# A change to a kernel

A Trainium2 kernel in raw Bass. Each change is traced through the code before it is run; then its result is given, and at the end why.

## The inputs

From the reference program:

~~~python
D_MODEL = 1024
BATCH = 1
SEQ = 512
DEPTH = 1
DEC_BATCH = 1
DEC_SEQ = 32
PAST_LEN = 512
CHUNK = 64
GDN_HEADS = 8
GDN_DK = 128
GDN_DV = 128
GDN_DIM = GDN_HEADS * GDN_DK
GDN_VDIM = GDN_HEADS * GDN_DV
QKV_DIM = 2 * GDN_DIM + GDN_VDIM
CONV_W = 4
LRU_WIDTH = D_MODEL
LRU_BLOCKS = 8
LRU_BW = LRU_WIDTH // LRU_BLOCKS
LRU_C = 8.0
V_END = QKV_DIM
Z_END = V_END + GDN_VDIM
B_END = Z_END + GDN_HEADS
A_END = B_END + GDN_HEADS
LX_END = A_END + LRU_WIDTH
IN_DIM = LX_END + LRU_WIDTH
MIX_DIM = GDN_VDIM + LRU_WIDTH
N_EXPERTS = 64
TOP_K = 8
N_GROUPS = 8
TOPK_GROUPS = 4
EXPERT_FF = 256
SHARED_FF = 256
ROUTED_SCALE = 2.5
MOE_BLOCK = 128
DN_ALPHA = (2.0 * DEPTH) ** 0.25
DN_BETA = (8.0 * DEPTH) ** -0.25
LN_EPS = 1e-5
RMS_EPS = 1e-6
kernel_name = 'hybrid_gdn_rglru_moe_stream_step'
~~~

The reference program's inputs, by name, type and shape:

~~~text
x_prompt: float32 [1, 512, 1024]
x_sample: float32 [1, 32, 1024]
state_gdn_conv: float32 [1, 1, 3, 3072]
state_gdn: float32 [1, 1, 8, 128, 128]
state_lru_conv: float32 [1, 1, 3, 1024]
state_lru: float32 [1, 1, 1024]
w_in: float32 [1, 1024, 6160]
gdn_conv_w: float32 [1, 4, 3072]
gdn_a_log: float32 [1, 8]
gdn_dt_bias: float32 [1, 8]
gdn_norm_w: float32 [1, 128]
lru_conv_w: float32 [1, 4, 1024]
lru_conv_b: float32 [1, 1024]
lru_wa: float32 [1, 8, 128, 128]
lru_ba: float32 [1, 1024]
lru_wx: float32 [1, 8, 128, 128]
lru_bx: float32 [1, 1024]
lru_lambda: float32 [1, 1024]
w_out: float32 [1, 2048, 1024]
ln1_g: float32 [1, 1024]
ln1_b: float32 [1, 1024]
router_w: float32 [1, 1024, 64]
router_bias: float32 [1, 64]
exp_w_gate: float32 [1, 64, 1024, 256]
exp_w_up: float32 [1, 64, 1024, 256]
exp_w_down: float32 [1, 64, 256, 1024]
sh_w_gate: float32 [1, 1024, 256]
sh_w_up: float32 [1, 1024, 256]
sh_w_down: float32 [1, 256, 1024]
ln2_g: float32 [1, 1024]
ln2_b: float32 [1, 1024]
~~~

## The kernel

This version passes the check below. Parts that the changes do not touch are left out, as marked.

~~~python
import functools
from contextlib import ExitStack
import numpy as np
import concourse.bass as bass
from concourse import mybir
F32 = mybir.dt.float32
BF16 = mybir.dt.bfloat16
I32 = mybir.dt.int32
U32 = mybir.dt.uint32
F32R = mybir.dt.float32r
ALU = mybir.AluOpType
ACT = mybir.ActivationFunctionType
AX = mybir.AxisListType
P = 128
D = 1024
# ... lines 16 to 18 left out
DC = D // P
TILES = SEQ // P
QKV = 3 * D
CONV = 4
NQ = QKV // P
NCH = 6 * D // P
# ... lines 25 to 27 left out
TW = S0 + DEC + 1
HALF = TW // 2
RW = TW + GAP
NE = 64
TOPK = 8
# ... lines 33 to 35 left out
FF = 256
FC = FF // P
T = SEQ + DEC
# ... lines 39 to 63 left out
    def __init__(self, engine, sem, base=0):
        self.engine, self.sem, self.n, self.base = engine, sem, 0, base
# ... lines 66 to 97 left out
class Memory:
    def __init__(self, nc, ctx):
        self.nc, self.ctx = nc, ctx
# ... lines 101 to 104 left out
        self.passed = ctx.enter_context(nc.semaphore("waits_passed"))
        self.ids = self.sbuf(ctx, "slot_ids", NE * 4, U32)
        self.cleared = ctx.enter_context(nc.semaphore("table_cleared"))
        self.bank = [ctx.enter_context(nc.psum_tensor(f"bank{i}", [P, 512], F32)) for i in range(8)]
    def sbuf(self, ctx, name, words, dt=F32):
        return ctx.enter_context(self.nc.sbuf_tensor(name, [P, words], dt))
    def mixed_rows(self, ctx):
        self.zt = self.sbuf(ctx, "zt", DC * TW)
        self.lru = self.sbuf(ctx, "lru", DC * TW)
    def delta_inputs(self, ctx):
        self.qkv = self.sbuf(ctx, "qkv", NQ * TW)
        self.decay = self.sbuf(ctx, "decay", 8 * (TILES + 1) * H)
    def shared_weights(self, ctx):
        self.wide = self.sbuf(ctx, "wide", 2 * DC * D)
        self.last_down = self.sbuf(ctx, "last_down", FC * D)
        self.w_gu = [self.carve(self.wide, i * W_GU, W_GU) for i in range(RAW)]
        self.w_dn = [self.carve(tile, at, FC, D) for tile, at in
# ... lines 122 to 127 stand in the diff
        n = int(np.prod(dims))
        view = tile[:, at:at + n]
        if len(dims) > 1:
            names = [f"d{i}" for i in range(len(dims))]
            view = view.rearrange(f"p ({' '.join(names)}) -> p {' '.join(names)}", **dict(zip(names, dims)))
        return view
def projection_stage(nc, mem, dram):
    with ExitStack() as ctx:
        def sem(name):
            return ctx.enter_context(nc.semaphore(name))
        C, PR = mem.consts, mem.params
        carve = mem.carve
        def take(name, *dims, dt=F32):
            return carve(mem.sbuf(ctx, name, int(np.prod(dims)), dt), 0, *dims)
        w_raw = [take(f"w_raw{i}", DC, P) for i in range(2)]
        w_hi = [take(f"w_hi{i}", DC, P, dt=F32R) for i in range(2)]
        w_lo = [take(f"w_lo{i}", DC, P, dt=F32R) for i in range(2)]
# ... lines 145 to 151 left out
        x_t, mult = zt, zt
        lru = carve(mem.lru, 0, DC, TW)
# ... lines 154 to 158 left out
        small = ctx.enter_context(nc.sbuf_tensor("small", [P, 640], F32))
# ... lines 160 to 167 left out
        tails = ctx.enter_context(nc.sbuf_tensor("tails", [P, 32, 2 * GAP], F32))
# ... lines 169 to 172 left out
        s_whi, s_wlo = sem("w_hi_ready"), sem("w_lo_ready")
# ... lines 174 to 184 left out
        s_out = sem("outputs_stored")
        s_empty = sem("empty_entries_ready")
        spent = range(s_const.num, s_empty.num + 1)
        empty = mem.ids[:, :].bitcast(F32).rearrange("p (e c) -> p e c", c=4)
        block = ctx.enter_context(nc.Block())
        @block.sync
        def _(sp):
            def load(m, i, first=False):
                if not first:
                    sp.wait_ge(s_wlo, m - 1)
# ... lines 195 to 199 left out
            for half in range(2):
                ks = slice(4 * half, 4 * half + 4)
                sp.dma_start(x_t[:, ks, :], dram["x_t"][:, ks, :]).then_inc(s_x[half], 16)
# ... lines 203 to 210 left out
            for chunk in range(TILES + 1):
                sp.dma_start(table[chunk], mem.ids[:, :]).then_inc(mem.cleared, 16)
# ... lines 213 to 216 left out
            sp.dma_start(dram["lru_last"], last_h).then_inc(s_out, 16)
            sp.wait_ge(s_conv, 32)
            sp.dma_start(dram["tails"], tails[:, :, :]).then_inc(s_out, 16)
            sp.wait_ge(s_out, 32)
# ... lines 221 to 224 left out
        def project(pe, n, j, first=False):
            pe.wait_ge(s_wlo, n + 1)
            if not first:
                pe.wait_ge(s_psum, n - 1)
            wh, wl = w_hi[j % 2], w_lo[j % 2]
# ... lines 230 to 241 left out
        def project_ba(pe):
            pe.wait_ge(s_wba, 16)
            for k in range(DC):
                if k % 4 == 0:
                    pe.wait_ge(s_x[k // 4], 16)
                for half in range(2):
                    last = nc.tensor.matmul(mem.bank[4 + half][0:2 * H, 0:HALF], w_ba[:, k, :],
                                            x_t[:, k, half * HALF:(half + 1) * HALF],
# ... lines 250 to 293 left out
        def _(act):
            def split(m):
                if m < NCH:
                    act.wait_ge(s_win[m % 2], (m // 2 + 1) * 16)
                    nc.scalar.activation(w_hi[m % 2], w_raw[m % 2], ACT.Copy).then_inc(s_whi, 1)
            def evacuate(n):
# ... lines 300 to 303 left out
                two_halves(n, halves(raw[m % 4][:, GAP:RW]), ACT.Copy).then_inc(s_psum, 1)
            def gate(b):
                act.wait_ge(s_gate, b + 1)
                for m, out in enumerate((t_r, t_i)):
                    for half, part in enumerate(halves(out[:, b, :])):
                        last = nc.scalar.activation(part, mem.bank[4 + 2 * m + half][:, 0:HALF], ACT.Tanh,
                                                    bias=gate_half[:, m * DC + b:m * DC + b + 1], scale=0.5)
                last.then_inc(s_gateread, 1)
                act.wait_ge(s_gateread, b + 1)
                nc.scalar.activation(mult[:, b, :], t_r[:, b, :], ACT.Tanh, bias=c_neg[:, b:b + 1],
                                     scale=c_neg[:, b:b + 1])
                nc.scalar.activation(t_r[:, b, :], t_r[:, b, :], ACT.Exp, bias=c_lru[:, b:b + 1],
                                     scale=c_lru[:, b:b + 1]).then_inc(s_a, 1)
# ... lines 317 to 320 left out
            def root(b):
                act.wait_ge(s_mult2, b + 1)
                nc.scalar.activation(mult[:, b, :], mult[:, b, :], ACT.Sqrt, scale=0.25).then_inc(s_mult, 1)
            def gelu(b):
                act.wait_ge(s_psum, 8 + b + 1)
                nc.scalar.activation(lru[:, b, :], lru[:, b, :], ACT.Gelu_apprx_tanh).then_inc(s_gelu, 1)
# ... lines 327 to 329 left out
            split(0)
            for k in range(DC):
                act.wait_ge(s_x[k // 4], 16)
                nc.scalar.activation(x_hi[:, k, :], x_t[:, k, :], ACT.Copy).then_inc(s_xhi, 1)
            split(1)
            act.wait_ge(s_soft_e, 1)
            nc.scalar.activation(soft_w, soft_w, ACT.Exp, scale=-1.0)
            nc.scalar.activation(nexp_a, PR("a_log"), ACT.Exp)
            nc.scalar.activation(beta, ba[:, :, 0:H], ACT.Tanh, scale=0.5).then_inc(s_exp, 1)
            for n in range(8):
                evacuate(n)
                split(n + 2)
                if n == 2:
                    act.wait_ge(s_gs, 1)
                    flat = [v.rearrange("p t h -> p (t h)") for v in (gsum, gneg, eg, egl, gtot)]
                    nc.scalar.activation(flat[0], mem.bank[5][:, 0:n_d], ACT.Copy)
                    nc.scalar.activation(flat[1], mem.bank[5][:, 0:n_d], ACT.Copy, scale=-1.0)
                    nc.scalar.activation(flat[2], mem.bank[5][:, 0:n_d], ACT.Exp)
                    nc.scalar.activation(flat[4], mem.bank[6][:, 0:n_d], ACT.Copy)
# ... lines 349 to 354 left out
            for n in range(8, 16):
                act.wait_ge(s_proj, n + 1)
                two_halves(n, halves(lru[:, n - 8, :]), ACT.Copy).then_inc(s_psum, 1)
                split(n + 2)
# ... lines 359 to 367 left out
            for n in range(16, 40):
                evacuate(n)
                split(n + 2)
# ... lines 371 to 378 left out
            for j in range(8):
                act.wait_ge(s_proj, 40 + j + 1)
                two_halves(j, halves(zt[:, j, :]), ACT.Silu).then_inc(s_psum, 1)
                split(42 + j)
        @block.vector
        def _(dve):
            steps = Steps(dve, s_v)
            def split(m):
                if m < NCH:
                    dve.wait_ge(s_whi, m + 1)
                    nc.vector.tensor_tensor(w_lo[m % 2], w_raw[m % 2], w_hi[m % 2], ALU.subtract).then_inc(s_wlo, 1)
            def convolve(n):
                m = n if n < 8 else n - 8
                r, acc = raw[m % 4], conv[m % 2]
                weight = PR("conv_w", 32, CONV)
# ... lines 394 to 400 left out
                steps.done(nc.vector.tensor_scalar(acc, r[:, 0:TW], weight[:, m, 0:1], PR("conv_b")[:, m:m + 1],
                                                   ALU.mult, ALU.add))
                split(n + 2)
                for k in range(1, CONV):
                    steps.wait()
                    last = nc.vector.scalar_tensor_tensor(xc[:, m, :] if m < 8 and k == CONV - 1 else acc,
                                                          r[:, k:k + TW], weight[:, m, k:k + 1], acc, ALU.mult, ALU.add)
# ... lines 408 to 426 left out
            def lru_output(b):
                dve.wait_ge(s_gelu, b + 1)
                dve.wait_ge(s_lru, b + 1)
                nc.vector.tensor_tensor(lru[:, b, :], lru[:, b, :], mult[:, b, :], ALU.mult).then_inc(s_lru_out, 1)
# ... lines 431 to 433 left out
            split(0)
            for k in range(DC):
                dve.wait_ge(s_xhi, k + 1)
                nc.vector.tensor_tensor(x_lo[:, k, :], x_t[:, k, :], x_hi[:, k, :], ALU.subtract).then_inc(s_xlo, 1)
            split(1)
# ... lines 439 to 476 left out
            for n in range(8, 16):
                split(n + 2)
# ... lines 479 to 493 left out
            for n in range(40, NCH):
                split(n + 2)
# ... lines 496 to 498 left out
def delta_rule_stage(nc, mem, dram, spent):
    with ExitStack() as ctx:
        def sem(name):
            return ctx.enter_context(nc.semaphore(name))
        C, PR = mem.consts, mem.params
        carve = mem.carve
# ... lines 505 to 516 left out
        small = ctx.enter_context(nc.sbuf_tensor("factors", [P, 256], F32))
# ... lines 518 to 522 left out
        ident_b = ctx.enter_context(nc.sbuf_tensor("ident_bf16", [P, P], BF16))
        future_b = ctx.enter_context(nc.sbuf_tensor("future_bf16", [P, 4 * P], BF16))
# ... lines 525 to 538 left out
        s_out = sem("states_stored")
        spent_here = range(s_state.num, s_out.num + 1)
        block = ctx.enter_context(nc.Block())
        groups = [(g, slice(4 * g, 4 * g + 4)) for g in range(2)]
        def in_bank(b, rows, width):
            return mem.bank[b][0:rows, :].rearrange("p (h i) -> p h i", h=4)[:, :, 0:width]
# ... lines 545 to 549 left out
        def _(sp):
            sp.dma_start(state[1], dram["state"]).then_inc(s_state, 16)
            sp.wait_ge(s_s, 2 * TILES)
            sp.dma_start(dram["states"][0], state[0]).then_inc(s_out, 16)
            sp.wait_ge(s_s, 2 * TILES + 2)
            sp.dma_start(dram["states"][1], state[1]).then_inc(s_out, 16)
            sp.wait_ge(s_out, 32)
        tiles = token_tiles()
        @block.tensor
        def _(pe):
# ... lines 560 to 627 left out
            def on_state(t, which, done, read=None):
# ... lines 629 to 632 left out
                elif t:
# ... lines 634 to 714 left out
        def _(act):
# ... lines 716 to 724 left out
            def v_and_k(t):
                w = tiles[t][2]
                for g, hs in groups:
                    act.wait_ge(s_vt, 2 * t + g + 1)
                    for h in range(4):
                        last = nc.scalar.activation(v_beta[t % 2][0:w, 4 * g + h, :], in_bank(g, w, P)[:, h, :], ACT.Copy,
                                                    scale=beta[0:w, t, 4 * g + h:4 * g + h + 1])
                    last.then_inc(s_vb, 1)
                act.wait_ge(s_norm, t + 1)
                for g, hs in groups:
                    act.wait_ge(s_kt, 2 * t + g + 1)
                    for h in range(4):
                        last = nc.scalar.activation(k_dec[t % 2][0:w, 4 * g + h, :], in_bank(2 + g, w, P)[:, h, :],
                                                    ACT.Copy, scale=kd_f[t % 2][0:w, 4 * g + h:4 * g + h + 1])
# ... lines 739 to 749 left out
            def from_state(t):
                w = tiles[t][2]
                for g, hs in groups:
# ... lines 753 to 755 left out
                    nc.scalar.activation(new[0:w, hs, :], in_bank(6 + g, w, P), ACT.Copy).then_inc(s_vns, 1)
                for g, hs in groups:
# ... lines 758 to 760 left out
                    for h in range(4):
                        last = nc.scalar.activation(o_state[0:w, 4 * g + h, :], in_bank(6 + g, w, P)[:, h, :], ACT.Copy,
                                                    scale=qs_f[t % 2][0:w, 4 * g + h:4 * g + h + 1])
# ... lines 764 to 830 left out
        def _(dve):
# ... lines 832 to 884 left out
            def join(t, level):
# ... lines 886 to 894 left out
                for g, hs in groups:
                    if not level:
                        dve.wait_ge(s_p, inverse_steps(t, level, g))
                        nc.vector.tensor_tensor(x_inv[0:w, hs, 0:w], eye, joined[0:w, hs, 0:w], ALU.subtract)
                    dve.wait_ge(s_px, inverse_steps(t, level, g))
                    if 0 < level < levels - 1:
                        nc.vector.tensor_tensor(x_inv[0:w, hs, 0:w], x_inv[0:w, hs, 0:w], in_bank(g, w, w),
                                                ALU.subtract)
                    nc.vector.tensor_tensor(xt[0:w, hs, 0:w], xt[0:w, hs, 0:w] if level else eye,
                                            in_bank(2 + g, w, w), ALU.subtract).then_inc(s_x, 1)
# ... lines 905 to 945 left out
            nc.vector.tensor_tensor(egd, gtot, gsum, ALU.subtract).then_inc(s_setup, 1)
# ... lines 947 to 957 left out
                if t and levels < 6:
                    o_factor(t - 1)
                if t:
                    gate(t - 1)
            t = TILES
            k_state_read(t)
            for part in (output, update):
                for g in range(2):
                    part(t, g)
            for part in (o_mean_square, o_factor, gate):
                part(t)
    return spent_here
W_GU = DC * 2 * FF
# ... lines 971 to 976 stand in the diff
    i = b % RAW
    expert = dram["w_exp"][b]
    sp.dma_start(mem.w_gu[i], expert[:, 0:W_GU]).then_inc(mem.gu_loaded[i], 16)
    sp.dma_start(mem.w_dn[i], expert[:, W_GU:W_EXP].rearrange("p (c n) -> p c n", c=FC)).then_inc(mem.dn_loaded[i], 16)
def read_tokens(pool, dram, into, index):
    return pool.indirect_dma_start(out=into, out_offset=None, in_=dram["h1"],
                                   in_offset=bass.IndirectOffsetOnAxis(ap=index, axis=0),
                                   bounds_check=T - 1, oob_is_err=False)
class Routing:
    def __init__(self, mem):
        at = 0
        def take(*dims):
            nonlocal at
# ... lines 990 to 993 left out
        self.ids = mem.carve(mem.ids, 0, NE, 4)
# ... lines 995 to 999 left out
def layer_norm(nc, steps, x, stats, gain, bias):
# ... lines 1001 to 1004 left out
    steps.done(nc.vector.scalar_tensor_tensor(x, x, stats[:, 12:13], gain, ALU.subtract, ALU.mult))
# ... lines 1006 to 1009 left out
def mixing_stage(nc, mem, dram, route, spent):
    with ExitStack() as ctx:
        def sem(name):
            return ctx.enter_context(nc.semaphore(name))
        C, PR = mem.consts, mem.params
        carve = mem.carve
        zt = carve(mem.zt, 0, DC, TW)
        lru = carve(mem.lru, 0, DC, TW)
        w_out = carve(mem.wide, 0, 2 * DC, D)
# ... lines 1019 to 1026 left out
        w_gu, w_dn, w_router, ln = take(DC, 2 * FF), take(FC, D), take(DC, NE), take(2, D)
        h1 = [take(D) for _ in range(TILES + 1)]
# ... lines 1029 to 1032 left out
        group_i, top_i = take(8).bitcast(U32), take(8).bitcast(U32)
        group_eq, group_on, penalty, top_v, total = take(NG, TOPG), take(NG), take(NG), take(8), take(2)
        expert, weight, rank = take(TOPK), take(TOPK), take(TOPK)
        hot, hot_s = take(TOPK, NE), take(TOPK, NE)
        entry_f = take(TILES + 1, TOPK, 4)
        entry = entry_f.bitcast(U32)
        dest = take(TILES + 1, TOPK).bitcast(U32)
        assert at <= n_work
        before_b, ones_b = (ctx.enter_context(nc.sbuf_tensor(n, [P, P], BF16)) for n in ("before_bf16", "ones_bf16"))
        s_w = [sem(f"w_out_loaded_{i}") for i in range(4)]
        s_sh, s_ln = sem("shared_loaded"), sem("norm_loaded")
        s_x = [sem(f"x_loaded_{t}") for t in range(TILES + 1)]
        s_mix, s_x1, s_h1, s_ht, s_htr = sem("mixed"), sem("mix_read"), sem("h1_ready"), sem("h1_transposed"), sem("h1_t_ready")
        s_scored, s_sc, s_gu, s_g, s_hid = (sem("scores_ready"), sem("scores_read"), sem("shared_up"),
# ... lines 1047 to 1053 stand in the diff
        block = ctx.enter_context(nc.Block())
        tiles = token_tiles()
        def pair(t):
            return (0, 6)[t % 2]
        @block.sync
        def _(sp):
            def load_x(t):
                w = tiles[t][2]
                sp.dma_start(h1[t][0:w], dram["x_rows"][P * t:P * t + w, :]).then_inc(s_x[t], 16)
            for i, (a, b) in enumerate(zip(W_OUT_PARTS, W_OUT_PARTS[1:])):
                sp.dma_start(w_out[:, a:b, :], dram["w_out"][:, a:b, :]).then_inc(s_w[i], 16)
            load_x(0)
            sp.dma_start(ln, dram["norms"][:, 0:2, :]).then_inc(s_ln, 16)
            sp.dma_start(w_router, dram["w_router"]).then_inc(s_sh, 16)
            load_x(1)
            n_gu = DC * 2 * FF
            sp.dma_start(w_gu, dram["w_sh"][:, 0:n_gu].rearrange("p (k n) -> p k n", k=DC)).then_inc(s_sh, 16)
            sp.dma_start(w_dn, dram["w_sh"][:, n_gu:].rearrange("p (k n) -> p k n", k=FC)).then_inc(s_sh, 16)
            for t in range(2, TILES + 1):
                load_x(t)
            for t, _, w, _, _ in tiles:
                sp.wait_ge(s_h1, t + 1)
                sp.dma_start(dram["h1"][P * t:P * t + w, :], h1[t][0:w]).then_inc(s_h1out[t], 16)
            sp.wait_ge(s_mix, TILES + 1)
            for b in range(RAW):
# ... lines 1079 to 1086 stand in the diff
                _, at, w, _, _ = tiles[t]
                if t >= 2 and chunks[0] == 0:
                    pe.wait_ge(s_x1, t - 1)
                for f in chunks:
                    if t == 0 and f in W_OUT_PARTS:
                        pe.wait_ge(s_w[W_OUT_PARTS.index(f)], 16)
                    half = (zt if f < DC else lru)[:, f % DC, at:at + w]
                    for n in range(2):
                        last = nc.tensor.matmul(mem.bank[pair(t) + n][0:w, :], half, w_out[:, f, 512 * n:512 * n + 512],
                                                start=(f == 0), stop=(f == 2 * DC - 1))
                if chunks[-1] == 2 * DC - 1:
                    last.then_inc(s_mix, 1)
            def score(t):
                w = tiles[t][2]
# ... lines 1101 to 1103 left out
                for k in range(DC):
                    last = nc.tensor.transpose(mem.bank[2 + k // 4][:, P * (k % 4):P * (k % 4) + w],
                                               h1[t][0:w, P * k:P * k + P], C("ident")[0:w, 0:w])
# ... lines 1107 to 1122 left out
            def shared_up(t):
# ... lines 1124 to 1126 left out
                for k in range(DC):
                    last = nc.tensor.matmul(mem.bank[5][0:w, :], h1_t[t % TILES][:, k, 0:w], w_gu[:, k, :],
# ... lines 1129 to 1178 left out
        def _(act):
            def scored(t):
# ... lines 1181 to 1184 left out
                for i in range(2):
                    last = nc.scalar.activation(h1_t[t % TILES][:, 4 * i:4 * i + 4, 0:w],
                                                mem.bank[2 + i][:, :].rearrange("p (k i) -> p k i", k=4)[:, :, 0:w],
                                                ACT.Copy)
# ... lines 1189 to 1192 left out
                nc.scalar.activation(scores[0:w], mem.bank[4][0:w, 0:NE], ACT.Tanh, scale=0.5).then_inc(s_sc, 1)
# ... lines 1194 to 1203 left out
            for t, _, w, _, _ in tiles:
# ... lines 1205 to 1207 left out
                nc.scalar.activation(hidden_t[:, :, 0:w], mem.bank[2][:, 0:FC * P]
                                     .rearrange("p (c i) -> p c i", c=FC)[:, :, 0:w], ACT.Copy).then_inc(s_hdr, 1)
# ... lines 1210 to 1212 left out
        def _(dve):
            steps = Steps(dve, s_v)
            nc.vector.tensor_copy(before_b[:, :], C("before"))
# ... lines 1216 to 1218 left out
            def choose(t):
# ... lines 1220 to 1252 left out
                steps.link(nc.vector.tensor_reduce(weight[0:w], hot_s[0:w], AX.X, ALU.add))
                steps.link(nc.vector.tensor_reduce(total[0:w, 0:1], weight[0:w], AX.X, ALU.add))
                steps.link(nc.vector.reciprocal(total[0:w, 1:2], total[0:w, 0:1]))
                steps.link(nc.vector.tensor_scalar(entry_f[0:w, t, :, 2], weight[0:w], total[0:w, 1:2],
# ... lines 1257 to 1266 left out
            def normalise(t):
# ... lines 1268 to 1270 left out
                for n in range(2):
                    half = h1[t][0:w, 512 * n:512 * n + 512]
# ... lines 1273 to 1276 left out
                layer_norm(nc, steps, h1[t][0:w], stats[0:w], ln[0:w, 0, :], ln[0:w, 1, :]).then_inc(s_h1, 1)
# ... lines 1278 to 1283 left out
            def add_shared(t):
# ... lines 1285 to 1287 left out
                for n in range(2):
                    half = h1[t][0:w, 512 * n:512 * n + 512]
# ... lines 1290 to 1292 left out
            def list_extra():
# ... lines 1294 to 1302 left out
                steps.link(nc.vector.tensor_tensor(r.first, r.upto, r.n, ALU.subtract))
# ... lines 1304 to 1309 left out
                steps.link(nc.vector.scalar_tensor_tensor(r.extra_col[:, 1:2], C("row"), 1.0, r.extra_col[:, 1:2],
                                                          ALU.add, ALU.subtract))
# ... lines 1312 to 1333 left out
        def _(pool):
# ... lines 1335 to 1344 left out
            pool.dma_start(mem.ids[:, :], dram["slots"].rearrange("(c p e) w -> c p (e w)", p=P, e=NE)[0])\
# ... lines 1346 to 1350 left out
            for b in range(ROWS):
                read_tokens(pool, dram, mem.rows[b], route.ids[:, b, 0:1]).then_inc(mem.rows_gathered[b], 16)
def expert_stage(nc, mem, dram, route):
    with ExitStack() as ctx:
        def sem(name):
            return ctx.enter_context(nc.semaphore(name))
        C = mem.consts
        carve = mem.carve
        def take(name, *dims, dt=F32):
            return carve(mem.sbuf(ctx, name, int(np.prod(dims)), dt), 0, *dims)
        w_gu, w_dn = mem.w_gu, mem.w_dn
        w_hi = [take(f"gate_up_hi{i}", W_GU, dt=F32R) for i in range(2)]
        w_lo = [take(f"gate_up_lo{i}", W_GU, dt=F32R) for i in range(2)]
        x_hi = [take(f"rows_hi{i}", DC, P, dt=F32R) for i in range(2)]
        x_lo = [take(f"rows_lo{i}", DC, P, dt=F32R) for i in range(2)]
# ... lines 1366 to 1373 stand in the diff
        extra_weight = extra_ids[:, 2:3].bitcast(F32)
        s_gu_w, s_dn_w = mem.gu_loaded, mem.dn_loaded
        s_whi, s_wlo = sem("weights_hi_ready"), sem("weights_lo_ready")
        s_rows = mem.rows_gathered
        s_xt, s_xhi, s_xlo = sem("row_halves_transposed"), sem("row_halves_hi_ready"), sem("row_halves_lo_ready")
# ... lines 1379 to 1385 stand in the diff
                                               sem("extra_hidden_transposed"), sem("extra_hidden_t_ready"))
        s_xdn, s_xy0, s_xy1, s_xout = (sem("extra_down_ready"), sem("extra_y_left_ready"), sem("extra_y_right_ready"),
                                       sem("extra_y_stored"))
        block = ctx.enter_context(nc.Block())
        def extra_blocks(engine, body):
            n = engine.value_load(route.n_extra[0:1, 0:1], min_val=0, max_val=EXTRA)
            with engine.If(n > 0):
                with engine.Fori(0, EXTRA) as i:
                    with engine.If(i < n):
                        body(i)
                    engine.nop()
# ... lines 1397 to 1414 stand in the diff
                sp.wait_ge(s_xfree, i + 1)
                sp.sem_inc(mem.passed, 1)
                table = dram["slots"].rearrange("(c p e) w -> c p e w", p=P, e=NE)
                sp.dma_start(extra_ids[:, :], table[bass.ds(c, 1), :, bass.ds(e, 1), :].rearrange("c p e w -> (c p e) w"))\
                    .then_inc(s_xload, 16)
                expert = dram["w_exp"][bass.ds(e, 1)].rearrange("e p n -> (e p) n")
                sp.dma_start(w_gu[0], expert[:, 0:W_GU]).then_inc(s_xload, 16)
                sp.dma_start(w_dn[0], expert[:, W_GU:W_EXP].rearrange("p (c n) -> p c n", c=FC)).then_inc(s_xload, 16)
            extra_blocks(sp, extra)
        @block.gpsimd
        def _(pool):
            def write_rows(source, index):
                return pool.indirect_dma_start(out=dram["expert_rows"],
                                               out_offset=bass.IndirectOffsetOnAxis(ap=index, axis=0),
                                               in_=source, in_offset=None, bounds_check=T * TOPK - 1, oob_is_err=False)
            def gather(b):
                if b >= NE:
                    return
                pool.wait_ge(s_xt, 2 * (b - ROWS) + 2)
                read_tokens(pool, dram, rows[b % ROWS], ids[:, b, 0:1]).then_inc(s_rows[b % ROWS], 16)
# ... lines 1435 to 1448 stand in the diff
                pool.sem_inc(mem.passed, 1)
                read_tokens(pool, dram, rows[0], extra_ids[:, 0:1]).then_inc(s_xrows, 16)
                pool.wait_ge(s_xy0, i + 1)
                pool.sem_inc(mem.passed, 1)
                pool.wait_ge(s_xy1, i + 1)
                pool.sem_inc(mem.passed, 1)
                write_rows(y[0], extra_ids[:, 1:2]).then_inc(s_xout, 16)
                pool.wait_ge(s_xout, i * 16 + 16)
                pool.sem_inc(s_xfree, 1)
            extra_blocks(pool, extra)
        @block.tensor
        def _(pe):
            def transpose_rows(b):
                if b == NE:
                    return
                pe.wait_ge(s_rows[b % ROWS], 16 * (b // ROWS + 1))
                if b:
                    pe.wait_ge(s_xlo, 2 * b)
                for h in range(2):
                    for k in range(4):
                        at = P * (4 * h + k)
                        last = nc.tensor.transpose(mem.bank[h][:, P * k:P * k + P], rows[b % ROWS][:, at:at + P], C("ident"))
                    last.then_inc(s_xt, 1)
            def up(b):
                i = b % 2
                out = mem.bank[2 + i][:, :]
                pe.wait_ge(s_xlo, 2 * b + 2)
# ... lines 1476 to 1483 stand in the diff
                    last = nc.tensor.matmul(out, x_lo[i][:, k, :], w_hi[i][:, at], start=False, stop=(k == DC - 1))
                last.then_inc(s_gu, 1)
            def transpose_hidden(b):
                pe.wait_ge(s_hid, b + 1)
                if b:
                    pe.wait_ge(s_hdr, b)
                for c in range(FC):
                    last = nc.tensor.transpose(mem.bank[6][:, P * c:P * c + P], hidden[:, P * c:P * c + P], C("ident"))
                last.then_inc(s_hdt, 1)
            def down(b):
                pe.wait_ge(s_hdr, b + 1)
                pe.wait_ge(s_dn_w[b % RAW], 16 * (b // RAW + 1))
                for n, (read, done) in enumerate(((s_y0, s_dn0), (s_y1, s_dn1))):
                    if b:
                        pe.wait_ge(read, b)
                    for c in range(FC):
                        last = nc.tensor.matmul(mem.bank[4 + n][:, :], hidden_t[:, c, :],
                                                w_dn[b % RAW][:, c, 512 * n:512 * n + 512],
# ... lines 1502 to 1511 left out
            def extra(i):
                pe.wait_ge(s_xrows, i * 16 + 16)
                pe.sem_inc(mem.passed, 1)
                for h in range(2):
                    for k in range(4):
                        at = P * (4 * h + k)
                        last = nc.tensor.transpose(mem.bank[h][:, P * k:P * k + P], rows[0][:, at:at + P], C("ident"))
# ... lines 1519 to 1521 left out
                for k in range(DC):
                    last = nc.tensor.matmul(mem.bank[2][:, :], x_t[:, k, :], w_gu[0][:, 512 * k:512 * k + 512],
# ... lines 1524 to 1539 left out
        def _(act):
            def split(b, u):
                if b >= NE:
                    return
                if u == 0:
                    act.wait_ge(s_gu_w[b % RAW], 16 * (b // RAW + 1))
                    if b >= 2:
                        act.wait_ge(s_gu, b - 1)
                nc.scalar.activation(half(w_hi[b % 2], u), half(w_gu[b % RAW], u), ACT.Copy).then_inc(s_whi, 1)
            def read_rows(b):
                if b >= NE:
                    return
                if b >= 2:
                    act.wait_ge(s_gu, b - 1)
                for h in range(2):
                    act.wait_ge(s_xt, 2 * b + h + 1)
                    nc.scalar.activation(x_hi[b % 2][:, 4 * h:4 * h + 4, :], in_fours(mem.bank[h]), ACT.Copy)\
# ... lines 1557 to 1571 stand in the diff
                    act.wait_ge(s_hid, b)
                nc.scalar.activation(act_g, mem.bank[2 + b % 2][:, 0:FF], ACT.Silu).then_inc(s_g, 1)
                read_rows(b + 1)
                split(b + 2, 0)
                if b:
                    write_y(b - 1)
                split(b + 2, 1)
            write_y(NE - 1)
            def extra(i):
                act.wait_ge(s_xrt, i + 1)
                act.sem_inc(mem.passed, 1)
                for h in range(2):
                    last = nc.scalar.activation(x_t[:, 4 * h:4 * h + 4, :], in_fours(mem.bank[h]), ACT.Copy)
                last.then_inc(s_xtr, 1)
                act.wait_ge(s_xgu, i + 1)
                act.sem_inc(mem.passed, 1)
                nc.scalar.activation(act_g, mem.bank[2][:, 0:FF], ACT.Silu).then_inc(s_xg, 1)
                act.wait_ge(s_xdn, i + 1)
                act.sem_inc(mem.passed, 1)
                nc.scalar.activation(y[0][:, 0:512], mem.bank[4][:, :], ACT.Copy, scale=extra_weight).then_inc(s_xy0, 1)
            extra_blocks(act, extra)
        @block.vector
        def _(dve):
# ... lines 1595 to 1601 stand in the diff
                if b >= NE:
                    return
                for h in range(2):
                    dve.wait_ge(s_xhi, 2 * b + h + 1)
                    at = slice(4 * h, 4 * h + 4)
                    nc.vector.tensor_tensor(x_lo[b % 2][:, at, :], in_fours(mem.bank[h]), x_hi[b % 2][:, at, :],
# ... lines 1608 to 1622 stand in the diff
                    dve.wait_ge(s_hdt, b)
                nc.vector.tensor_tensor(hidden, act_g, mem.bank[2 + b % 2][:, FF:2 * FF], ALU.mult).then_inc(s_hid, 1)
                split_rows(b + 1)
                split(b + 2, 0)
                if b:
                    write_y(b - 1)
                dve.wait_ge(s_hdt, b + 1)
                if b:
                    dve.wait_ge(s_dn1, b)
                nc.vector.tensor_copy(hidden_t, mem.bank[6][:, 0:FC * P].rearrange("p (c i) -> p c i", c=FC))\
                    .then_inc(s_hdr, 1)
                split(b + 2, 1)
            write_y(NE - 1)
            def extra(i):
# ... lines 1637 to 1645 left out
                nc.vector.tensor_scalar(y[0][:, 512:D], mem.bank[5][:, :], extra_weight, None, ALU.mult).then_inc(s_xy1, 1)
            extra_blocks(dve, extra)
def combine_stage(nc, mem, dram, route):
    with ExitStack() as ctx:
        def sem(name):
            return ctx.enter_context(nc.semaphore(name))
# ... lines 1652 to 1654 left out
        got = [take(f"expert_rows{i}", TOPK, D) for i in range(2)]
        acc = [take(f"sum{i}", D) for i in range(2)]
        out = [take(f"out{i}", D) for i in range(2)]
        ln = take("norm", 2, D)
# ... lines 1659 to 1665 left out
        s_out = [sem("y_stored_0"), sem("y_stored_1")]
        block = ctx.enter_context(nc.Block())
# ... lines 1668 to 1671 left out
        def _(sp):
            def load(t):
                w = tiles[t][2]
                def rows(part):
# ... lines 1676 to 1679 left out
                rows(0)
                if t >= 2:
                    sp.wait_ge(s_gain, t - 1)
                sp.dma_start(acc[t % 2][0:w], dram["residual"][P * t:P * t + w, :]).then_inc(s_acc[t % 2], 16)
                rows(1)
# ... lines 1685 to 1687 left out
            for t, _, w, _, _ in tiles:
# ... lines 1689 to 1691 left out
                sp.dma_start(dram["y"][P * t:P * t + w, :], out[t % 2][0:w]).then_inc(s_out[t % 2], 16)
            sp.wait_ge(s_out[0], 48)
            sp.wait_ge(s_out[1], 32)
# ... lines 1695 to 1707 left out
        def finish(act, t):
# ... lines 1709 to 1713 left out
            nc.scalar.activation(acc[t % 2][0:w], acc[t % 2][0:w], ACT.Identity, bias=st[:, 18:19],
                                 scale=st[:, 15:16]).then_inc(s_norm, 1)
# ... lines 1716 to 1720 left out
        def _(pool):
            pool.wait_ge(s_ln, 16)
            for t, _, w, _, _ in tiles:
                i = t % 2
                pool.wait_ge(s_norm, t + 1)
                if t >= 2:
                    pool.wait_ge(s_out[i], 16 * (t // 2))
# ... lines 1728 to 1759 left out
def build(nc, dram):
    with ExitStack() as ctx:
        dram = dict(dram, h1=nc.dram_tensor("h1_rows", (T, D), F32, kind="Internal").ap(),
                    residual=nc.dram_tensor("residual_rows", (T, D), F32, kind="Internal").ap(),
                    slots=nc.dram_tensor("slot_table", (RANKS * NE, 4), U32, kind="Internal").ap(),
                    expert_rows=nc.dram_tensor("expert_rows", (T * TOPK, D), F32, kind="Internal").ap())
        mem = Memory(nc, ctx)
# ... lines 1767 to 1801 left out
def kernel(**inputs):
# ... lines 1803 to 1807 left out
    def rows(a):
        return np.broadcast_to(a.reshape(1, -1), (P, a.size))
    both = np.concatenate([x["x_prompt"][0], x["x_sample"][0]])
    x_t = np.zeros((P, DC, TW), np.float32)
    x_t[:, :, :SEQ] = feature_major(both[:SEQ], DC)
    x_t[:, :, S0:S0 + DEC] = feature_major(both[SEQ:], DC)
    w = x["w_in"][0]
    v_end, z_end = QKV, QKV + D
    lx, ly = z_end + 2 * H, z_end + 2 * H + D
    order = np.concatenate([w[:, lx:lx + D], w[:, ly:ly + D], w[:, :v_end], w[:, v_end:z_end]], 1)
# ... lines 1818 to 1822 left out
    params = np.concatenate([
# ... lines 1824 to 1827 left out
        rows(x["gdn_dt_bias"][0]), rows(x["gdn_a_log"][0]), x["gdn_norm_w"][0].reshape(P, 1),
        rows(x["router_bias"][0]),
    ], 1)
    gates = np.concatenate([x["lru_wa"][0], x["lru_wx"][0]]).transpose(1, 0, 2)
    w_gu = np.stack([x["exp_w_gate"][0], x["exp_w_up"][0]], 2).reshape(NE, DC, P, 2 * FF).transpose(0, 2, 1, 3)
    w_dn = x["exp_w_down"][0].reshape(NE, FC, P, D).transpose(0, 2, 1, 3)
    w_exp = np.concatenate([w_gu.reshape(NE, P, -1), w_dn.reshape(NE, P, -1)], 2)
    s_gu = np.stack([x["sh_w_gate"][0], x["sh_w_up"][0]], 1).reshape(DC, P, 2 * FF).transpose(1, 0, 2)
    s_dn = x["sh_w_down"][0].reshape(FC, P, D).transpose(1, 0, 2)
    w_sh = np.concatenate([s_gu.reshape(P, -1), s_dn.reshape(P, -1)], 1)
    ins = {
        "consts": constant_tables(), "params": params, "x_t": x_t, "x_rows": both, "w_in": w_in, "w_ba": w_ba,
        "gates": gates, "state": x["state_gdn"][0, 0].transpose(1, 0, 2),
        "w_out": x["w_out"][0].reshape(2 * DC, P, D).transpose(1, 0, 2),
        "norms": np.stack([rows(x[n][0]) for n in ("ln1_g", "ln1_b", "ln2_g", "ln2_b")], 1),
# ... lines 1843 to 1845 left out
    outs = {
        "y": (T, D), "tails": (P, 32, 2 * GAP), "states": (2, P, H, P), "lru_last": (P, DC, 2),
    }
    nc = bacc.Bacc("TRN2", target_bir_lowering=False, num_devices=1)
    dram = {}
    for name, a in ins.items():
        dram[name] = nc.dram_tensor(f"in_{name}", a.shape, mybir.dt.from_np(a.dtype), kind="ExternalInput").ap()
    for name, shape in outs.items():
        dram[name] = nc.dram_tensor(f"out_{name}", shape, F32, kind="ExternalOutput").ap()
# ... lines 1855 to 1860 left out
    def result(which):
        return (tail(DC, 32, which), states[which].transpose(1, 0, 2)[None, None], tail(0, DC, which),
                last[:, :, which].T.reshape(1, 1, D))
    return (y[:SEQ][None], y[SEQ:][None], *result(0), *result(1))
~~~

## The check

Each version is built for the chip and then run in the instruction-level simulator with its race detector on. The run must end, and the outputs must be finite and agree with the reference within bounds. A version can fail by a data race, a semaphore race, a deadlock, NaN or inf, wrong values, a read of memory that it has not written, or a refusal by the build. The simulator fills memory that was never written with NaN and refuses most reads of bytes that still belong to an earlier tile. The race detector takes semaphore waits and drains, with what follows from them, as order. Queue order serves between TensorE's matmuls and transposes, except in the row-tile case below; on another engine it does not order a compute instruction's write after an earlier compute instruction's read, whatever the distance. It also counts as data races, when nothing orders them, two engines on one PSUM bank and 32-partition quadrant, reads included; two matmuls from different row tiles of one tiling mode into one bank and quadrant; and two Pool instructions in which different Q7 cores both read or both write the same 16 partitions, the cores being counted from each operand's start partition. A wait on an engine's compute instruction covers its earlier compute instructions. Most reads of SBUF or PSUM bytes last written under another tensor's name are refused, padding included.

## Change 1, to the kernel above

~~~diff
--- before.py
+++ after.py
@@ -122,6 +122,7 @@
                      ((self.wide, RAW * W_GU), (self.wide, RAW * W_GU + FC * D), (self.last_down, 0))]
         self.rows = [self.carve(self.zt, D * i, D) for i in range(ROWS)]
         self.rows_gathered = [ctx.enter_context(self.nc.semaphore(f"rows_gathered_{i}")) for i in range(ROWS)]
+        self.residual_stored = ctx.enter_context(self.nc.semaphore("residual_stored"))
         self.gu_loaded, self.dn_loaded = ([ctx.enter_context(self.nc.semaphore(f"expert_{n}_loaded_{i}"))
                                            for i in range(RAW)] for n in ("gate_up", "down"))
     def carve(self, tile, at, *dims):
@@ -971,6 +972,7 @@
 W_EXP = W_GU + FC * D
 BY_TENSOR = 4
 RAW = 3
+Y_ROWS = 3
 ROWS = 3
 HALF_GU = W_GU // 2
 def load_expert(sp, mem, dram, b):
@@ -1047,7 +1049,6 @@
                                             sem("shared_gate_ready"), sem("shared_hidden"))
         s_hdt, s_hdr, s_dn, s_acc = sem("hidden_transposed"), sem("hidden_t_ready"), sem("shared_down"), sem("residual_ready")
         s_h1out = [sem(f"h1_stored_{t}") for t in range(TILES + 1)]
-        s_accout = sem("residual_stored")
         s_sel, s_rank, s_placed, s_count = sem("chosen_ready"), sem("ranks_ready"), sem("entries_placed"), sem("experts_counted")
         s_extra, s_extra_row, s_v = sem("extra_blocks"), sem("extra_blocks_rows"), sem("mix_vector_steps")
         s_listed, s_ids = sem("entries_listed"), sem("slot_ids_loaded")
@@ -1079,8 +1080,7 @@
                 load_expert(sp, mem, dram, b)
             for t, _, w, _, _ in tiles:
                 sp.wait_ge(s_acc, t + 1)
-                sp.dma_start(dram["residual"][P * t:P * t + w, :], h1[t][0:w]).then_inc(s_accout, 16)
-            sp.wait_ge(s_accout, 16 * (TILES + 1))
+                sp.dma_start(dram["residual"][P * t:P * t + w, :], h1[t][0:w]).then_inc(mem.residual_stored, 16)
         @block.tensor
         def _(pe):
             def mix(t, chunks):
@@ -1366,8 +1366,8 @@
         rows = mem.rows
         act_g, hidden = (carve(mem.zt, D * ROWS + FF * i, FF) for i in range(2))
         hidden_t = carve(mem.zt, D * ROWS + 2 * FF, FC, P)
-        y = [carve(mem.lru, D * i, D) for i in range(2)]
-        x_t = carve(mem.lru, 2 * D, DC, P)
+        y = [carve(mem.lru, D * i, D) for i in range(Y_ROWS)]
+        x_t = carve(rows[1], 0, DC, P)
         extra_ids = ctx.enter_context(nc.sbuf_tensor("extra_ids", [P, 4], U32))
         ids = route.ids
         weight = mem.ids[:, :].bitcast(F32).rearrange("p (e c) -> p e c", c=4)
@@ -1379,7 +1379,7 @@
         s_gu, s_g, s_hid, s_hdt, s_hdr = (sem("up_ready"), sem("gate_ready"), sem("hidden_ready"),
                                           sem("hidden_transposed"), sem("hidden_t_ready"))
         s_dn0, s_dn1, s_y0, s_y1 = sem("down_left_ready"), sem("down_right_ready"), sem("y_left_ready"), sem("y_right_ready")
-        s_out = [sem("y_stored_0"), sem("y_stored_1")]
+        s_out = [sem(f"y_stored_{i}") for i in range(Y_ROWS)]
         s_xfree, s_xload, s_xrows, s_xrt, s_xtr = (sem("extra_buffers_free"), sem("extra_loaded"), sem("extra_rows_gathered"),
                                                    sem("extra_rows_transposed"), sem("extra_rows_t_ready"))
         s_xgu, s_xg, s_xhid, s_xhdt, s_xhdr = (sem("extra_up_ready"), sem("extra_gate_ready"), sem("extra_hidden_ready"),
@@ -1397,18 +1397,23 @@
             engine.nop()
         def half(x, u):
             return x[:, HALF_GU * u:HALF_GU * u + HALF_GU]
+        def quarter(x, q):
+            return x[:, W_GU // 4 * q:W_GU // 4 * (q + 1)]
         def in_fours(bank):
             return bank[:, :].rearrange("p (k i) -> p k i", k=4)
+        def splits(b):
+            return 4 if b == 0 else 2 * b + 4
         @block.sync
         def _(sp):
             for b in range(RAW - 2, NE):
                 if RAW <= b + 2 < NE:
-                    sp.wait_ge(s_wlo, 2 * (b + 2 - RAW) + 2)
+                    sp.wait_ge(s_wlo, splits(b + 2 - RAW))
                     sp.dma_start(w_gu[(b + 2) % RAW], dram["w_exp"][b + 2, :, 0:W_GU]).then_inc(s_gu_w[(b + 2) % RAW], 16)
                 if b >= RAW:
                     sp.wait_ge(s_dn1, b - RAW + 1)
                     sp.dma_start(w_dn[b % RAW], dram["w_exp"][b, :, W_GU:W_EXP].rearrange("p (c n) -> p c n", c=FC))\
                         .then_inc(s_dn_w[b % RAW], 16)
+            sp.wait_ge(mem.residual_stored, 16 * (TILES + 1))
             def extra(i):
                 e = sp.value_load(route.extra_expert[0:1, bass.ds(i, 1)], min_val=0, max_val=NE - 1)
                 c = sp.value_load(route.extra_chunk[0:1, bass.ds(i, 1)], min_val=1, max_val=TILES)
@@ -1435,14 +1440,14 @@
             def scatter(b):
                 pool.wait_ge(s_y0, b + 1)
                 pool.wait_ge(s_y1, b + 1)
-                write_rows(y[b % 2], ids[:, b, 1:2]).then_inc(s_out[b % 2], 16)
+                write_rows(y[b % Y_ROWS], ids[:, b, 1:2]).then_inc(s_out[b % Y_ROWS], 16)
             for b in range(ROWS, 2 * ROWS):
                 gather(b)
             for b in range(NE):
                 scatter(b)
                 gather(b + 2 * ROWS)
-            for i in range(2):
-                pool.wait_ge(s_out[i], 16 * (NE // 2))
+            for i in range(Y_ROWS):
+                pool.wait_ge(s_out[i], 16 * len(range(i, NE, Y_ROWS)))
             pool.sem_inc(s_xfree, 1)
             def extra(i):
                 pool.wait_ge(s_xload, i * 48 + 48)
@@ -1476,8 +1481,10 @@
                 if b >= 2:
                     pe.wait_ge(s_hid, b - 1)
                 for k in range(DC):
-                    if k % 4 == 0:
-                        pe.wait_ge(s_wlo, 2 * b + k // 4 + 1)
+                    if b == 0 and k % 2 == 0:
+                        pe.wait_ge(s_wlo, k // 2 + 1)
+                    elif k % 4 == 0:
+                        pe.wait_ge(s_wlo, splits(b - 1) + k // 4 + 1)
                     at = slice(512 * k, 512 * k + 512)
                     nc.tensor.matmul(out, x_hi[i][:, k, :], w_hi[i][:, at], start=(k == 0), stop=False)
                     nc.tensor.matmul(out, x_hi[i][:, k, :], w_lo[i][:, at], start=False, stop=False)
@@ -1557,15 +1564,20 @@
                         .then_inc(s_xhi, 1)
             def write_y(b):
                 act.wait_ge(s_dn0, b + 1)
-                if b >= 2:
-                    act.wait_ge(s_out[b % 2], 16 * (b // 2))
-                nc.scalar.activation(y[b % 2][:, 0:512], mem.bank[4][:, :], ACT.Copy, scale=weight[:, b, 2:3])\
+                if b >= Y_ROWS:
+                    act.wait_ge(s_out[b % Y_ROWS], 16 * (b // Y_ROWS))
+                nc.scalar.activation(y[b % Y_ROWS][:, 0:512], mem.bank[4][:, :], ACT.Copy, scale=weight[:, b, 2:3])\
                     .then_inc(s_y0, 1)
-            for b in range(2):
-                for u in range(2):
-                    split(b, u)
-                if b == 0:
-                    read_rows(0)
+            def split_first(q):
+                if q == 0:
+                    act.wait_ge(s_gu_w[0], 16)
+                nc.scalar.activation(quarter(w_hi[0], q), quarter(w_gu[0], q), ACT.Copy).then_inc(s_whi, 1)
+            split_first(0)
+            read_rows(0)
+            for q in range(1, 4):
+                split_first(q)
+            for u in range(2):
+                split(1, u)
             for b in range(NE):
                 act.wait_ge(s_gu, b + 1)
                 if b:
@@ -1595,7 +1607,7 @@
             def split(b, u):
                 if b >= NE:
                     return
-                dve.wait_ge(s_whi, 2 * b + u + 1)
+                dve.wait_ge(s_whi, splits(b - 1) + u + 1)
                 nc.vector.tensor_tensor(half(w_lo[b % 2], u), half(w_gu[b % RAW], u), half(w_hi[b % 2], u),
                                         ALU.subtract).then_inc(s_wlo, 1)
             def split_rows(b):
@@ -1608,15 +1620,20 @@
                                             ALU.subtract).then_inc(s_xlo, 1)
             def write_y(b):
                 dve.wait_ge(s_dn1, b + 1)
-                if b >= 2:
-                    dve.wait_ge(s_out[b % 2], 16 * (b // 2))
-                nc.vector.tensor_scalar(y[b % 2][:, 512:D], mem.bank[5][:, :], weight[:, b, 2:3], None, ALU.mult)\
+                if b >= Y_ROWS:
+                    dve.wait_ge(s_out[b % Y_ROWS], 16 * (b // Y_ROWS))
+                nc.vector.tensor_scalar(y[b % Y_ROWS][:, 512:D], mem.bank[5][:, :], weight[:, b, 2:3], None, ALU.mult)\
                     .then_inc(s_y1, 1)
-            for b in range(2):
-                for u in range(2):
-                    split(b, u)
-                if b == 0:
-                    split_rows(0)
+            def split_first(q):
+                dve.wait_ge(s_whi, q + 1)
+                nc.vector.tensor_tensor(quarter(w_lo[0], q), quarter(w_gu[0], q), quarter(w_hi[0], q),
+                                        ALU.subtract).then_inc(s_wlo, 1)
+            split_first(0)
+            split_rows(0)
+            for q in range(1, 4):
+                split_first(q)
+            for u in range(2):
+                split(1, u)
             for b in range(NE):
                 dve.wait_ge(s_g, b + 1)
                 if b:
~~~

### Trace

1. The diff in order.
 - `Memory.shared_weights`: new semaphore `residual_stored`.
 - Constants: `Y_ROWS = 3`.
 - Mixing stage: `s_accout` is dropped. The five residual stores count on `mem.residual_stored`, and the closing `sp.wait_ge(s_accout, 16 * (TILES + 1))` goes.
 - Expert buffers: `y` has three slots in `mem.lru`; `x_t` moves to `rows[1]`; `s_out` has three semaphores.
 - Helpers `quarter` and `splits`. SP waits `splits(b + 2 - RAW)`, and later for `residual_stored`.
 - Pool: scatter and final waits by `Y_ROWS`.
 - PE `up`: quarter waits for block 0, `splits` afterwards.
 - ACT and DVE: `write_y` by `Y_ROWS`, and the first split in quarters.

2. Are the counts of `s_whi` and `s_wlo` right? Block 0 gives 4 increments and every later block 2, so the totals are 4, 6, 8. `splits(0)` = 4, `splits(1)` = 6, `splits(63)` = 130, as needed. DVE for b=1 waits `splits(0)+u+1` = 5 and 6; for b=30 it waits `splits(29)+1` = 63 and then 64; for b=63, 129 and 130. ACT's increments arrive in that order. The counts hold.

3. Do PE's waits cover what it reads? A quarter is 4096/4 = 1024 words, two chunks of 512. In block 0, k=0 waits 1, k=2 waits 2, k=6 waits 4, which matches quarters 0, 1 and 3. For b=1, k=0 waits 5 (chunks 0 to 3) and k=4 waits 6. Closed by `pe.wait_ge(s_wlo, splits(b - 1) + k // 4 + 1)`.

4. Can the new prologue lock up? ACT runs quarter 0, then `read_rows(0)`, which needs `s_xt` from PE's transposes of gathered rows, and those need only `rows_gathered` at b=0. DVE runs quarter 0 at `s_whi` 1, then `split_rows(0)` at `s_xhi` 1 and 2, then the other quarters. Each engine produces in the order in which the next consumes, so no cycle forms.

5. Is a weight slot refilled too early? SP at b=1 loads block 3 into slot 0 after `splits(0)` = 4, all of DVE's reads; each DVE read waited for ACT's read of the same part. At b=61 it loads block 63 after `splits(60)` = 124, the total through block 60. `w_hi[0]` for block 2 is rewritten after `s_gu` 1, behind the matmuls of block 0. Ordered.

6. Three `y` slots. Block 3 reuses slot 0 after `s_out[0]` reaches 16; block 30 reuses slot 0 at 160, after the ten stores of 0 to 27; block 63 waits 16·21 = 336 on slot 0, with 21 earlier stores. Final targets are 22, 21 and 21 times 16, summing to 64 stores. Only one store per slot is in flight, so 16-step counts are sound. The three slots need 3072 words of `lru`, which holds 8·TW, more than 4096. Both halves are written before `scatter` reads them, through `s_y0` and `s_y1`.

7. `x_t` in `rows[1]`: does a gather or transpose still use those bytes? In `extra`, only `rows[0]` is gathered. ACT writes `x_t` after `act.wait_ge(s_xrt, i + 1)`, an increment from PE after all its main-loop transposes, which themselves waited for the gathers. The name is `zt` throughout, and 1024 words equal DC·P. No conflict.

8. The removed wait. The stores are `sp.dma_start(dram["residual"][...], h1[t][0:w])`, so each DMA reads SBUF `h1[t]`. On the DRAM side, SP now waits `16 * (TILES + 1)` = 80 before `extra_blocks`, and so before the expert stage ends and `combine_stage` loads `residual`. That half is kept. The SBUF half is another matter: does anything wait for the read of `h1` before its bytes are handed on?

9. Where is `h1`? It comes from `take(D)` in the mixing stage's work area, which `assert at <= n_work` bounds; the allocation line is left out. It cannot be in `wide`, since `w_out` fills all 16384 words, and `zt` and `lru` hold the mix operands. The takes printed before it are 4096 + 2048 + 512 + 2048 = 8704 words, so `h1` covers about words 8704 to 13824.

10. The expert stage allocates `w_hi` 2·4096, `w_lo` 2·4096, `x_hi` and `x_lo` 4·1024: 20480 words, 80 KiB. `zt`, `lru`, `wide` and `last_down` persist at over 104 KiB, and the Trainium skill gives about 208 KiB usable. The work area needs at least 54 KiB up to the end of `h1`, so the two stages cannot lie side by side and share space. From a common base, words 8192 to 12288 are `w_lo[0]` and 12288 to 16384 are `w_lo[1]`, which cover all five `h1` tiles. The exact base is not printed, but `h1` would need over 11000 further words in front of it to escape.

11. Could the end of the mixing block order the DMA? For an SP DMA such as these stores, an engine's drain or barrier covers only instructions, whereas the DMA runs on its own engines; the Trainium skill names the full completion semaphore as the ordering a kernel author has. The code itself treats transfers as outliving the block: `gu_loaded` and `rows_gathered` are awaited only in the next stage. The projection and delta stages each end on an explicit `sp.wait_ge(s_out, 32)`.

12. Who waits on `residual_stored`? Only SP, after its 63-trip loop. DVE's `split_first(0)` writes `w_lo[0]` after `s_whi` 1, which follows from `gu_loaded[0]` and ACT alone. `split(1, u)` writes `w_lo[1]` after `s_whi` 5. Neither chain contains a residual store. SP's loop itself needs `s_wlo` 4 first, so SP's wait comes after the writes of `w_lo[0]`. The Trainium skill says completion is not first-in first-out, and the weight loads in these chains were issued before the residual stores, so they do not stand in for it.

13. Weighing: split counts, slots and waits close. The DMA read of `h1` against the writes of the new weight halves has no order, on any schedule, given the overlap that the sizes force. The forecast is a data race between a residual store and an early expert-stage write. What uncertainty remains is the unprinted placement of the work area.

Verdict before the run: it fails with a data race (chance of passing: 10 in 100).

### Result

The version failed with a data race.

~~~text
RaceCondition: Single-core race (core 0)
WRITE(gate_up_lo0) without proper synchronization with prior op READ(mixing_work) that updates residual_stored to 16, but this WRITE only waited on residual_stored >= 0. The prior op is SDMA packets on HWDGE queue of SP (qSPDynamicHW) engines 0,1,2,3,4,5,6,7,8,9,10,11,12,13,14,15 (#88 on engine 0).
Prior Instruction I-5426 :  SP DMACopy wait:S[residual_ready]>=1 out=[dt.float32@residual_rows_set:[[1024, 128], [1, 1024]]] in=[dt.float32@mixing_work_set+8704:[[20352, 128], [1, 1024]]] queue=qSPDynamicHW mode=Copy oob_is_err=True cce_op=AluOpType.bypass single_packet=False ant_dge_precooked=True  update:S[residual_stored]+=16
Current Instruction I-11822 : DVE TensorTensor wait:S[weights_hi_ready]>=1 out=[dt.float32r@gate_up_lo0_set:[[4096, 128], [1, 1024]]] in=[dt.float32@wide_set:[[16384, 128], [1, 1024]], dt.float32r@gate_up_hi0_set:[[4096, 128], [1, 1024]]] op=AluOpType.subtract  update:S[weights_lo_ready]++1
~~~

## Trying a fix

Step 12 found this: the `residual_stored` DMA reads `mixing_work` from word 8704, which is `h1[0]`, while DVE's `split_first(0)` writes `gate_up_lo0` after only `weights_hi_ready` 1. DVE, which writes both `w_lo` buffers, must wait for all five stores: 80.

~~~diff
--- before.py
+++ after.py
@@ -1629,4 +1629,5 @@
                 nc.vector.tensor_tensor(quarter(w_lo[0], q), quarter(w_gu[0], q), quarter(w_hi[0], q),
                                         ALU.subtract).then_inc(s_wlo, 1)
+            dve.wait_ge(mem.residual_stored, 16 * (TILES + 1))
             split_first(0)
             split_rows(0)
~~~

The full count of 80 puts every residual read before DVE's first write to either low half. From a common base, `h1` spans words 8704 to 13824, inside `w_lo[0]` and `w_lo[1]` at 8192 to 16384. The stores were issued in the previous stage, so no cycle arises, and SP's later wait still guards DRAM. The risk is an unprinted base offset that lets ACT's `w_hi[1]` touch `h1`, or a later hidden fault; both look small. Chance of passing: 89 in 100.

The patched version passed the check.

The run confirms that DVE's wait for 80 removes the race and that nothing hidden showed behind it; the patched version was not run on a chip. It cures the fault. "must wait" overstates DVE's place: a wait by ACT before its `split_first(0)` would also reach DVE through `s_whi`. Given up is the overlap of DVE's first splits with the stores. SP's later wait is now implied by `s_wlo`.

## Why change 1 failed

The deciding rule, from the Trainium skill, is that the full completion semaphore is the ordering an author has for a DMA; it has to reach the engine that rewrites the source as well as the reader of the destination. Before the change `sp.wait_ge(s_accout, 16 * (TILES + 1))` inside the mixing block protected the `h1` bytes. On a chip a late store could send weight halves into `residual`; not run.

The trace in hindsight. The forecast of a data race was right. Steps 9 to 12 decided it, and they hold: the sizes force the overlap, and SP's wait does not hold DVE. Recounted: 20480 words are 80 KiB and 13824 words are 54 KiB, so with over 104 KiB persistent the sum passes 208 KiB. The message confirms the overlap that step 10 inferred from an unprinted base. Step 7 rests on left-out PE lines that raise `s_xrt`. The patched version keeps the closing wait out of the mixing stage, where the stores are still issued, and keeps the split counts, `Y_ROWS` and the moved `x_t`, and passed.

To carry over. When the wait that ends a stage is moved into the next stage, check both ends of the DMA: besides the readers of its destination, list which engines next write the source's SBUF bytes, and check that each such write is ordered after the DMA's full count, by a wait on the writing engine or through a chain of semaphores from an engine that waited.
